# A change to a kernel

A Trainium2 kernel in raw Bass. Each change is traced through the code before it is run; then its result is given, and at the end why.

## The inputs

From the reference program:

~~~python
D_MODEL = 1024
BATCH = 1
SEQ = 256
DEPTH = 2
N_MIXERS = 2
N_A_LAYERS = (DEPTH + 1) // 2
N_B_LAYERS = DEPTH // 2
N_HEADS = 16
HEAD_DIM = 64
N_KV_HEADS = 4
GROUP = N_HEADS // N_KV_HEADS
IDX_HEADS = 8
IDX_DIM = 64
TOPK_MAX = 256
Q_BLOCK = 128
Q_W = N_HEADS * HEAD_DIM
KV_W = N_KV_HEADS * HEAD_DIM
IQ_W = IDX_HEADS * IDX_DIM
DSA_WIDTHS = (Q_W, KV_W, KV_W, IQ_W, IDX_DIM, IDX_HEADS)
DSA_IN = sum(DSA_WIDTHS)
DSA_SPLITS = tuple(int(s) for s in np.cumsum(DSA_WIDTHS)[:-1])
RWKV_HEAD = 64
RWKV_HEADS = D_MODEL // RWKV_HEAD
DECAY_LORA = 64
AAA_LORA = 64
GATE_LORA = 160
GN_EPS = 64e-5
D_FF = 2816
N_MOD = 9
RMS_EPS = 1e-6
kernel_name = "hybrid_dsa_rwkv7_macaron_adaln"
~~~

The reference program's inputs, by name, type and shape:

~~~text
x: float32 [1, 256, 1024]
c: float32 [1, 1024]
ada_w: float32 [2, 1024, 9216]
ada_b: float32 [2, 9216]
ffn_w_gu: float32 [2, 2, 1024, 5632]
ffn_w_down: float32 [2, 2, 2816, 1024]
dsa_w_in: float32 [1, 1024, 2120]
dsa_q_norm: float32 [1, 64]
dsa_k_norm: float32 [1, 64]
dsa_ik_norm: float32 [1, 64]
dsa_w_out: float32 [1, 1024, 1024]
rwkv_mu: float32 [1, 6, 1024]
rwkv_w_rkv: float32 [1, 3, 1024, 1024]
rwkv_w0: float32 [1, 1024]
rwkv_w1: float32 [1, 1024, 64]
rwkv_w2: float32 [1, 64, 1024]
rwkv_a0: float32 [1, 1024]
rwkv_a1: float32 [1, 1024, 64]
rwkv_a2: float32 [1, 64, 1024]
rwkv_g1: float32 [1, 1024, 160]
rwkv_g2: float32 [1, 160, 1024]
rwkv_k_k: float32 [1, 1024]
rwkv_k_a: float32 [1, 1024]
rwkv_r_k: float32 [1, 16, 64]
rwkv_ln_w: float32 [1, 1024]
rwkv_ln_b: float32 [1, 1024]
rwkv_w_out: float32 [1, 1024, 1024]
~~~

## The kernel

This version passes the check below. Parts that the changes do not touch are left out, as marked.

~~~python
import itertools
from contextlib import ExitStack
import concourse.bass as bass
from concourse import mybir
P = 128
F32 = mybir.dt.float32
F32R = mybir.dt.float32r
BF16 = mybir.dt.bfloat16
ALU = mybir.AluOpType
ACT = mybir.ActivationFunctionType
AX = mybir.AxisListType
RMS_EPS = 1e-6
def trunk(nc, a, out):
    SEQ, D = a["x"].shape[1:]
    TT = SEQ // P
    KD = D // P
    FF = a["ffn_w_down"].shape[2]
    FB = 256
    NB = FF // FB
    HD = 64
    QH = a["dsa_w_out"].shape[1] // HD
    KVH = 4
# ... lines 23 to 25 left out
    CH = 32
    NC = SEQ // CH
    RH = a["rwkv_r_k"].shape[1]
    WA, GL = a["rwkv_w1"].shape[2], a["rwkv_g1"].shape[2]
# ... lines 30 to 34 left out
    HALF = 512
# ... lines 36 to 40 left out
    ADA_FRONT = 4
# ... lines 42 to 48 left out
    with ctx:
# ... lines 50 to 55 left out
        def place(name, shape, dt=F32, at=None):
            size = 1
            for n in shape[1:]:
                size *= n
            size *= 2 if dt == BF16 else 4
            start = top["at"] if at is None else at
            t = nc.alloc_sbuf_tensor_at(name, shape, dt, offset=start)
            if at is None:
                top["at"] = -(-(start + size) // 32) * 32
            return t
# ... lines 66 to 72 left out
        h = place("h", [P, TT, D])
# ... lines 74 to 80 stand in the diff
        stat = place("stat", [P, 16])
# ... lines 82 to 84 left out
        cols = place("cols", [P, 6, KD])
        rk_heads = place("rk_heads", [P, KD, 2])
        chunk_decay = place("chunk_decay", [P, KD, NC])
# ... lines 88 to 97 left out
        hid = place("hid", [P, TT, FB])
# ... lines 99 to 101 left out
        xn = place("xn", [P, 2, HALF])
# ... lines 103 to 108 left out
        spare_at = top["at"]
# ... lines 110 to 119 left out
        r0 = mods_at
        K1 = 1024
# ... lines 122 to 124 left out
        uT = place("uT", [P, KD, SEQ], at=dn_at)
        xxT = place("xxT", [P, KD, SEQ], at=dn_at + 8 * K1)
        wa2 = place("wa2", [P, D], at=dn_at + 16 * K1)
# ... lines 128 to 133 left out
        mix_g = place("mix_g", [P, KD, SEQ], at=r0)
# ... lines 135 to 142 stand in the diff
        keep = place("keep", [P, KD * SEQ], at=dn_at + 48 * K1)
        cum = place("cum", [P, KD, SEQ], at=r0 + 8 * K1)
        decay_in = place("decay_in", [P, KD, SEQ], at=dn_at + 48 * K1)
        gain = place("gain", [P, KD, SEQ], at=dn_at)
        decay_before, negT = sigT, sigT
        bT, kdT, rT = aT, gain, decay_in
# ... lines 149 to 151 left out
        v_tok = place("v_tok", [P, TT, D], at=r0)
        r_tok = place("r_tok", [P, TT, HALF], at=dn_at + 28 * K1)
# ... lines 154 to 158 left out
        U = place("U", [P, TT, D], at=raw2_at)
        g2 = place("g2", [P, 2, D], at=gl_at + 24 * K1)
        a_tok = place("a_tok", [P, TT, D], at=gu_at)
        b_tok = place("b_tok", [P, TT, D], at=dn_at + 32 * K1)
        kd_tok = place("kd_tok", [P, TT, D], at=xT_at)
# ... lines 164 to 166 left out
        WT = place("WT", [P, KD, SEQ], at=dn_at + 40 * K1)
        ln = place("ln", [P, 2, D], at=dn_at + 16 * K1)
        late = place("late", [P, TT, D], at=dn_at)
        y_tok = [place("y_tok_0", [P, D], at=dn_at + 8 * K1), place("y_tok_1", [P, D], at=dn_at + 16 * K1)]
        gn_sq = place("gn_sq", [P, D], at=dn_at + 20 * K1)
        S_part = place("S_part", [P, KD, HD], at=dn_at + 24 * K1)
        S = [place("S_0", [P, KD, HD], at=r0 + 16 * K1), place("S_1", [P, KD, HD], at=r0 + 18 * K1)]
# ... lines 174 to 185 left out
        probs = [place("probs_0", [P, 4, SEQ], at=r0), place("probs_1", [P, 4, SEQ], at=r0 + 4 * K1),
                 place("probs_2", [P, 4, SEQ], at=xT_at + 12 * K1)]
# ... lines 188 to 191 left out
        bank = [ctx.enter_context(nc.psum_tensor(f"bank{i}", [P, HALF], F32)) for i in range(8)]
        acc = [[bank[0], bank[1]], [bank[2], bank[3]]]
        G = [bank[4], bank[5]]
        TB = [bank[6], bank[7]]
        consts = sem("consts")
# ... lines 197 to 211 left out
        g_ready = [sem("g_ready_0"), sem("g_ready_1")]
# ... lines 213 to 265 left out
        lora_ready = sem("lora_ready")
        wa_hid_ready = sem("wa_hid_ready")
# ... lines 268 to 286 left out
        wt_out = sem("wt_out")
        u_mm = sem("u_mm")
        u_ready = sem("u_ready")
        s_mm = sem("s_mm")
        s_ready = sem("s_ready")
        ys_ready = sem("ys_ready")
        g_out = sem("g_out")
        pairs_mm = sem("pairs_mm")
        pairs_out = sem("pairs_out")
# ... lines 296 to 301 left out
        proj_out = sem("proj_out")
# ... lines 303 to 311 left out
        zeroed = sem("zeroed")
# ... lines 313 to 319 left out
        DSA_IN = [(2048, DSA_SMALL, lambda t: z_small[:, t, :]), (3 * HALF, HALF, lambda t: z[:, t, 3 * HALF:4 * HALF]),
# ... lines 321 to 323 left out
        GROUPS = [(2, "ik", None, 0), (0, "iq", 0, 0), (1, "iq", 1, 0), (0, "q", 0, 0), (1, "q", 1, 0), (7, "k", 0, 0),
# ... lines 325 to 328 left out
        K_BLOCK, V_BLOCK, R_BLOCK, RWKV_OUT0 = 40, 42, 44, 46
# ... lines 330 to 334 left out
        g_ready_rwkv = sem("g_ready_rwkv")
# ... lines 336 to 343 left out
        def run_blocks(eng, f, step):
            for first, count, loop in blocks_of(f):
# ... lines 346 to 349 left out
                else:
                    with eng.Fori(first, first + count - 1, 2) as b:
                        step(b, first % 2, first < nv)
                        step(b + 1, (first + 1) % 2, first < nv)
        def by_e(x, e):
# ... lines 355 to 360 stand in the diff
        def sbuf_block(t, c):
            return inv[chunk_rows(c), t, :, :]
        block = ctx.enter_context(nc.Block())
        @block.sync
        def _(sp):
            x = a["x"].rearrange("b (t p) d -> p (b t) d", p=P)
            sp.dma_start(ccol[:], a["c"].rearrange("b (k p) -> p (b k)", p=P)).then_inc(c_in, 16)
            sp.wait_ge(consts, 1)
# ... lines 369 to 536 left out
        @block.gpsimd
# ... lines 538 to 548 stand in the diff
                    pool.wait_ge(made, counts[t])
                    own = buf[:, t, t * P:(t + 1) * P]
                    nc.gpsimd.affine_select(out=own, in_=own, compare_op=ALU.is_ge, fill=fill, base=0,
# ... lines 552 to 564 left out
            for c in range(4):
                pool.wait_ge(masks_made, made["masks"] + c)
                rows = chunk_rows(c)
                block_of = masks[rows, :, rows]
                nc.gpsimd.tensor_tensor(chunk_masks[rows, :, :], block_of, block_of, ALU.mult).then_inc(masks_made, 1)
            pool.wait_ge(masks_made, 11)
            causal(relu_used, (2, 6), score, NEG, score_masked)
# ... lines 572 to 578 stand in the diff
            def ada_total(v, spread):
# ... lines 580 to 589 left out
            def front_total(j):
                pe.wait_ge(front_step, sum(KD - n for n in ON_PE[:j + 1]))
                nc.tensor.matmul(TB[j % 2][:], ones[:], front_acc[j % 2], start=False, stop=True).then_inc(ada_sum, 1)
            def ffn_total(f, b):
# ... lines 594 to 596 left out
                nc.tensor.matmul(TB[0][:], ones_r[:], acc_lo[:], start=False, stop=True).then_inc(ada_sum, 1)
            def turn_x(q, parts=range(4)):
                for i in parts:
# ... lines 600 to 606 stand in the diff
                nc.tensor.matmul(out_ap, sta_hi, mov_lo, start=False, stop=False, skip_group_check=True)
                return nc.tensor.matmul(out_ap, sta_lo, mov_hi, start=False, stop=stop, skip_group_check=True)
            def turn_tile(q, t):
# ... lines 610 to 616 stand in the diff
                for k in ks:
# ... lines 618 to 655 left out
            def turn_hidden(ub, half, first=False):
                pe.wait_ge(hid_ready[half], ub + 1)
# ... lines 658 to 664 stand in the diff
                if half == 0:
                    pe.wait_ge(last_ready, f + 1)
                for d in range(2):
                    cols = slice(d * HALF, (d + 1) * HALF)
# ... lines 669 to 738 left out
            def dsa(q):
# ... lines 740 to 747 left out
                def turn_group(g):
# ... lines 749 to 757 left out
                    else:
                        block = IQ if what == "iq" else (Q1 if first else Q0)
                        pe.wait_ge(z_out[t], block + 1)
                        c0 = 3 * HALF if what == "iq" else 0
                        tiles = [z[:, t, c0 + (first + j) * P:c0 + (first + j + 1) * P] for j in range(4)]
# ... lines 763 to 769 stand in the diff
                    keys = (t + 1) * P
# ... lines 771 to 773 left out
                    for j in range(len(even)):
                        for b, hh in ((be, even[j]), (bo, odd[j])):
                            rows = slice(hh % 2 * HD, hh % 2 * HD + HD)
# ... lines 777 to 792 left out
                def turn_probs(j):
                    for e in range(2):
                        pe.wait_ge(probs_ready, 4 * j + 2 * e + 2)
                        if j:
                            pe.wait_ge(probsT_ready, 2 * j - 1 + e)
# ... lines 798 to 804 stand in the diff
                    if j >= 2:
# ... lines 806 to 846 left out
            def rwkv(q):
# ... lines 848 to 861 left out
                    mm.then_inc(lora_ready, 1)
# ... lines 863 to 870 stand in the diff
                    par, half = slot_of(n, i)
                    first = n - n % 2
# ... lines 873 to 875 left out
                    for t in tiles:
                        ts = slice(t * P, (t + 1) * P)
# ... lines 878 to 887 left out
                def some(stream, n):
                    for _ in range(n):
                        next(stream, None)
                def turn_k(d):
                    into = ((bank[0], bank[1]), (bank[2], bank[3])) if d == 0 else ((TB[0], TB[1]), (bank[2], bank[3]))
                    pe.wait_ge(proj_out, 2 * d + 2)
                    pe.wait_ge(kk_normed, 2 * d + 2)
# ... lines 895 to 901 stand in the diff
                    pe.wait_ge(ab_ready, d + 1)
                    for j in range(4):
                        for n in range(NC):
                            for e in range(2):
                                part = (half_of(e), 4 * d + j, chunk_of(n))
                                t, cc = divmod(n, 4)
# ... lines 908 to 935 left out
                def x1(t, into):
                    pe.wait_ge(pairs_out, 2)
                    pe.wait_ge(proj_out, 8)
# ... lines 939 to 942 left out
                def turn_r(d):
                    into = G if d == 0 else bank[2:4]
# ... lines 945 to 951 stand in the diff
                pe.wait_ge(wa_hid_ready, 1)
# ... lines 953 to 956 left out
                pe.wait_ge(wa_hid_ready, 2)
# ... lines 958 to 990 left out
                srcs = [negT, kdT, bT]
                ring = TB + bank[0:2]
                def turn_tok(i):
                    what, t, d = i // 4, i // 2 % 2, i % 2
                    if i >= 4:
                        pe.wait_ge(tok_out, i - 3)
                    else:
# ... lines 998 to 1004 stand in the diff
# ... lines 1005 to 1010 left out
                def pairs(t, into):
                    for j in range(KD):
                        for cc in range(4):
                            for i, sta in enumerate((bT, kdT)):
                                for e in range(2):
                                    part = (half_of(e), j, chunk_of(4 * t + cc))
                                    mm = nc.tensor.matmul(into[e][chunk_of(cc), (2 * j + i) * CH:(2 * j + i + 1) * CH],
                                                          sta[part], rT[part], start=True, stop=True,
                                                          tile_position=(e * HD, cc * CH))
# ... lines 1020 to 1023 left out
                pairs_stream = itertools.chain(pairs(0, G), pairs(1, bank[2:4]))
                for i in range(6, 12):
                    turn_tok(i)
# ... lines 1027 to 1061 stand in the diff
                    for k in range(KD):
                        mm = nc.tensor.matmul(TB[0][:, t * RH + 2 * k:t * RH + 2 * k + 2],
# ... lines 1064 to 1070 left out
                def wt(t, into):
                    for j in range(KD):
                        for cc, dst in into:
                            rows = chunk_of(cc)
                            for e in range(2):
                                hh = 2 * j + e
                                mm = nc.tensor.matmul(dst[half_of(e), j * CH:(j + 1) * CH], a_tok[rows, t, hs(hh)],
                                                      inv[rows, t, hh, :], start=True, stop=True,
                                                      tile_position=(cc * CH, e * HD))
                            if j == KD - 1:
                                mm.then_inc(wt_ready, 1)
                u0(0)
                pe.wait_ge(pairs_out, 6)
                pe.wait_ge(bonus_out, 1)
# ... lines 1085 to 1134 stand in the diff
            pe.wait_ge(consts, 6)
# ... lines 1136 to 1146 left out
        def _(act):
# ... lines 1148 to 1218 left out
                def projected(i, t):
                    act.wait_ge(g_ready[t], DSA_BLOCK0 + i + 1)
                    nc.scalar.copy(DSA_IN[i][2](t), G[t][:, 0:DSA_IN[i][1]]).then_inc(z_out[t], 1)
                    if i >= KV:
                        act.wait_ge(z_out[t], i + 1)
                        dst, src = ((k_sq[:, t, :], z[:, t, 2 * HALF:2 * HALF + KVH * HD]) if i == KV else
                                    (q_sq[i - Q0][:, t, :], z[:, t, (i - Q0) * HALF:(i - Q0 + 1) * HALF]))
                        nc.scalar.activation(dst, src, ACT.Square).then_inc(squared, 1)
# ... lines 1227 to 1322 left out
            def rwkv(q):
# ... lines 1324 to 1335 left out
                def round_mix(m, halves=range(2)):
                    for half in halves:
                        ks = slice(4 * half, 4 * half + 4)
                        act.wait_ge(mix_ready, KD + (1, 4, 5)[m])
                        if m != MIX_K:
                            if half == 0:
                                act.wait_ge(half_done, 2 * m)
                            else:
                                act.wait_ge(g_ready[1], K_BLOCK + 2 * m)
                        nc.scalar.copy(xT_hi[:, ks, :], mixes[m][:, ks, :]).then_inc(mix_hi_ready, 1)
                def projected(n, banks, dst):
# ... lines 1347 to 1355 stand in the diff
                        nc.scalar.activation(dst[:, m, :], bank[m // 2][:, m % 2 * SEQ:(m % 2 + 1) * SEQ],
                                             ACT.Sigmoid, bias=cols[:, e, m:m + 1]).then_inc(wa_out, 1)
# ... lines 1358 to 1379 left out
                turned_tile(q, 1, plain=True)
# ... lines 1381 to 1392 stand in the diff
                nc.scalar.activation(decay_in[:], cum[:], ACT.Exp, scale=-DECAY).then_inc(decay_out, 1)
# ... lines 1394 to 1397 left out
                round_half(V_BLOCK, 0)
# ... lines 1399 to 1406 stand in the diff
                kk_roots(1)
                round_half(V_BLOCK + 1, 0)
# ... lines 1409 to 1420 stand in the diff
                def x1_to_U(t, banks):
# ... lines 1422 to 1451 left out
                def wt_out_of(c, src):
                    act.wait_ge(wt_ready, c + 1)
                    nc.scalar.copy(WT[:, :, c * CH:(c + 1) * CH], src[:, 0:KD * CH].rearrange("p (j c) -> p j c", c=CH)
                                   ).then_inc(wt_out, 1)
# ... lines 1456 to 1460 left out
                def y_squares(t):
                    for e in range(2):
                        act.wait_ge(gn_step, 2 * t + e + 1)
                        nc.scalar.activation(by_e(gn_sq[:], e), by_e(y_tok[t][:], e), ACT.Square).then_inc(y_squared, 1)
                def y_root(t):
                    act.wait_ge(var_ready, t + 1)
                    nc.scalar.activation(rstat[:, 64 + t * RH:64 + (t + 1) * RH], rstat[:, 32 + t * RH:32 + (t + 1) * RH],
                                         ACT.Sqrt).then_inc(root_ready, 1)
# ... lines 1469 to 1483 stand in the diff
                        act.wait_ge(ys_ready, 1)
# ... lines 1485 to 1585 left out
        def _(dve):
            count = {"step": 0, "root": 0}
            def chain(ins):
                count["step"] += 1
                ins.then_inc(dve_step, 1)
                dve.wait_ge(dve_step, count["step"])
# ... lines 1592 to 1714 left out
            def mixer_residual(q, t, n0, between=None):
                for d in range(2):
# ... lines 1717 to 1723 left out
                    nc.vector.tensor_tensor(h[:, t, cols], h[:, t, cols], xn[:, d], ALU.add).then_inc(h_ready, 1)
            def rwkv(q):
                def rest_half(n, i):
                    par, half = slot_of(n, i)
                    ks = slice(4 * half, 4 * half + 4)
                    dve.wait_ge(hi_ready[i], n + 1)
# ... lines 1730 to 1748 stand in the diff
                                                             in1=uT[:, k, :], op0=ALU.mult, op1=ALU.add)
                        if each or k == KD - 1:
                            ins.then_inc(mix_ready, 1)
# ... lines 1752 to 1805 left out
                def rp_masked(t):
                    for e in range(2):
# ... lines 1808 to 1811 left out
                        nc.vector.tensor_tensor(dst.rearrange("p j (a c) -> p j a c", a=2),
                                                src[:].rearrange("p (j a c) -> p j a c", a=2, c=CH), mask, ALU.mult
                                                ).then_inc(pairs_out, 1)
                def r_scaled(d):
                    for t in range(TT):
                        src = (G, bank[2:4])[d][t]
                        dve.wait_ge(turned, 8 + 6 * d + t + 1)
                        ins = nc.vector.tensor_tensor(part_of(rT, d, t), four(src), part_of(decay_in, d, t), ALU.mult)
                    ins.then_inc(r_ready, 1)
                mix_in(3, mix_w, True)
# ... lines 1822 to 1830 stand in the diff
                dve.wait_ge(cum_ready, 1)
                nc.vector.tensor_tensor(decay_before[:], cum[:], sigT[:], ALU.subtract).then_inc(cum_ready, 1)
# ... lines 1833 to 1836 left out
                dve.wait_ge(ln_in, 16)
# ... lines 1838 to 1844 stand in the diff
                    ins = nc.vector.tensor_scalar(gain[:, k, :], aT[:, k, :], cols[:, 3, k:k + 1], cols[:, 5, k:k + 1],
                                                  ALU.mult, ALU.add)
# ... lines 1847 to 1943 left out
                def rest_quarter(i, k0):
# ... lines 1945 to 1951 left out
                    if k0:
                        ins.then_inc(split[i], 1)
                def y_centred(e):
                    ye = by_e(y_tok[0][:], e)
                    mean = each_head(rstat_of(96, 0)).rearrange("p (j e) c -> p j e c", e=2)[:, :, e, :]
                    nc.vector.tensor_tensor(ye, ye, mean, ALU.subtract).then_inc(gn_step, 1)
                late_start(0)
                late_start(1)
# ... lines 1960 to 1969 stand in the diff
                        late_gate(0)
                    elif c == 2:
# ... lines 1972 to 1974 left out
                    elif c == 5:
                        y_centred(0)
# ... lines 1977 to 1988 stand in the diff
# ... lines 1989 to 2003 left out
                for d in range(2):
# ... lines 2005 to 2011 stand in the diff
# ... lines 2012 to 2264 left out
~~~

## The check

Each version is built for the chip and then run in the instruction-level simulator with its race detector on. The run must end, and the outputs must be finite and agree with the reference within bounds. A version can fail by a data race, a semaphore race, a deadlock, NaN or inf, wrong values, a read of memory that it has not written, or a refusal by the build. The simulator fills memory that was never written with NaN and refuses most reads of bytes that still belong to an earlier tile.

## Change 1, to the kernel above

~~~diff
--- before.py
+++ after.py
@@ -74,7 +74,7 @@
         xT_at = top["at"]
         xT_hi = place("xT_hi", [P, KD, SEQ], F32R)
         xT_lo = place("xT_lo", [P, KD, SEQ], F32R)
-        ident = place("ident", [P, P])
+        ident = place("ident", [P, P + 64])
         ones = place("ones", [P, P])
         ccol = place("ccol", [P, KD])
         cact = place("cact", [P, KD])
@@ -135,8 +135,8 @@
         mix_v = place("mix_v", [P, KD, SEQ], at=gu_at + 24 * K1)
         mix_r = place("mix_r", [P, KD, SEQ], at=gl_at + 24 * K1)
         mixes = [mix_k, mix_v, mix_r]
-        hid_wa = place("hid_wa", [P, SEQ], at=r0 + 16 * K1)
-        hid_g = place("hid_g", [P, 2, SEQ], at=r0 + 17 * K1)
+        hid_wa = place("hid_wa", [P, TT, P + HD], at=r0 + 16 * K1)
+        hid_g = place("hid_g", [P, 2, TT, P + HD], at=r0 + 16 * K1)
         kk_junk = place("kk_junk", [P, 8, HD], BF16, at=r0 + 19 * K1)
         sigT = place("sigT", [P, KD, SEQ], at=dn_at + 32 * K1)
         aT = place("aT", [P, KD, SEQ], at=dn_at + 40 * K1)
@@ -355,6 +355,14 @@
             return x.rearrange("p (j e c) -> p j e c", e=2, c=HD)[:, :, e, :]
         def chunk_rows(c):
             return slice(c * CH, (c + 1) * CH)
+        def place_of(j, cc):
+            return (cc + 2 * (j % 2)) % 4
+        def turned_by(j):
+            return slice(j % 2 * HD, j % 2 * HD + P)
+        def by_parity(x, o):
+            return x.rearrange("p (j o c) -> p j o c", o=2, c=P)[:, :, o, :]
+        def by_head_pair(x, e, o):
+            return x.rearrange("p (j o e c) -> p j o e c", o=2, e=2, c=HD)[:, :, o, e, :]
         def dram_block(i, t, c):
             rows = slice((4 * t + c) * RH, (4 * t + c + 1) * RH)
             return inv_dram[i][rows, :].rearrange("h (s u) -> s h u", s=CH)
@@ -538,11 +546,11 @@
         def _(pool):
             nc.gpsimd.memset(front_bias[:], 0.0).then_inc(consts, 1)
             nc.gpsimd.memset(stat[:, 8:9], RMS_EPS).then_inc(consts, 1)
-            nc.gpsimd.memset(ident[:], 0.0).then_inc(consts, 1)
+            nc.gpsimd.memset(ident[:, 0:P], 0.0).then_inc(consts, 1)
             nc.gpsimd.memset(ones[:], 1.0).then_inc(consts, 1)
             nc.gpsimd.memset(ada_bias[:], 0.0).then_inc(consts, 1)
             pool.wait_ge(consts, 5)
-            nc.gpsimd.affine_select(out=ident[:], in_=ident[:], compare_op=ALU.not_equal, fill=1.0, base=0,
+            nc.gpsimd.affine_select(out=ident[:, 0:P], in_=ident[:, 0:P], compare_op=ALU.not_equal, fill=1.0, base=0,
                                     pattern=[[-1, P]], channel_multiplier=1).then_inc(consts, 1)
             def causal(made, counts, buf, fill, masked):
                 for t in range(TT):
@@ -572,7 +580,7 @@
             causal(offset_ready, (1, 2), offset, HIDDEN, offset_masked)
             pool.wait_ge(mix_split, 2)
             nc.gpsimd.memset(keep[:], 1.0).then_inc(zeroed, 1)
-            pool.wait_ge(zeroed, 5)
+            pool.wait_ge(zeroed, 4)
             nc.gpsimd.memset(keep[:].rearrange("p (n c) -> p n c", c=CH)[:, :, 0:1], 0.0).then_inc(zeroed, 1)
         @block.tensor
         def _(pe):
@@ -600,7 +608,7 @@
                     pe.wait_ge(xn_ready, 4 * q + i + 1)
                     for k in range(4):
                         mm = nc.tensor.transpose(bank[4 + i][:, k * P:(k + 1) * P], xn[:, i % 2, k * P:(k + 1) * P],
-                                                 ident[:])
+                                                 ident[:, 0:P])
                     mm.then_inc(xn_turned, 1)
             def products(out_ap, sta_hi, sta_lo, mov_hi, mov_lo, start, stop):
                 nc.tensor.matmul(out_ap, sta_hi, mov_hi, start=start, stop=False, skip_group_check=True)
@@ -610,7 +618,7 @@
                 for d in range(2):
                     pe.wait_ge(xn_ready, 4 * q + 2 * t + d + 1)
                     for k in range(4):
-                        mm = nc.tensor.transpose(bank[2 * t + d][:, k * P:(k + 1) * P], xn[:, d, k * P:(k + 1) * P], ident[:])
+                        mm = nc.tensor.transpose(bank[2 * t + d][:, k * P:(k + 1) * P], xn[:, d, k * P:(k + 1) * P], ident[:, 0:P])
                     mm.then_inc(xn_turned, 1)
             def gate_up(n, par, half, width=HALF, ks=range(KD), g=None, split_k=None):
                 tok = slice(half * P, (half + 1) * P)
@@ -658,7 +666,7 @@
                 if not first:
                     pe.wait_ge(hT_ready[half], ub)
                 for t in range(2):
-                    mm = nc.tensor.transpose(TB[half][:, t * P:(t + 1) * P], hid[:, half, t * P:(t + 1) * P], ident[:])
+                    mm = nc.tensor.transpose(TB[half][:, t * P:(t + 1) * P], hid[:, half, t * P:(t + 1) * P], ident[:, 0:P])
                 mm.then_inc(t_ready[half], 1)
             def down_last(f, half):
                 pe.wait_ge(hT_ready[half], f * NB + NB)
@@ -763,7 +771,7 @@
                         if what == "q":
                             pe.wait_ge(relu_ready, {0: 3, 1: 4, 2: 6, 3: 5}[b])
                     for j, tile in enumerate(tiles):
-                        mm = nc.tensor.transpose(bank[b][:, j * P:(j + 1) * P], tile, ident[:])
+                        mm = nc.tensor.transpose(bank[b][:, j * P:(j + 1) * P], tile, ident[:, 0:P])
                     mm.then_inc(group_turned, 1)
                 def score_pair(i):
                     (be, t, even), (bo, _, odd) = SCORES[i], SCORES[i + 1]
@@ -798,7 +806,7 @@
                         for t in range(TT):
                             for k in range(t + 1):
                                 mm = nc.tensor.transpose(bank[4 + e][:, (t + k) * P:(t + k + 1) * P],
-                                                         probs[j % 3][:, 2 * e + t, k * P:(k + 1) * P], ident[:])
+                                                         probs[j % 3][:, 2 * e + t, k * P:(k + 1) * P], ident[:, 0:P])
                         mm.then_inc(probs_turned, 1)
                 def attend(j):
                     pe.wait_ge(probsT_ready, 2 * j + 2)
@@ -863,8 +871,9 @@
                 def lora_out(e):
                     rows = slice(e * WA, (e + 1) * WA)
                     for m in range(KD):
-                        mm = nc.tensor.matmul(bank[m // 2][:, m % 2 * SEQ:(m % 2 + 1) * SEQ],
-                                              wa2[rows, m * P:(m + 1) * P], hid_wa[rows, :], start=True, stop=True)
+                        mm = nc.tensor.matmul(bank[m // 2][:, m % 2 * SEQ:(m % 2 + 1) * SEQ].rearrange("p (t c) -> p t c", t=TT),
+                                              wa2[rows, m * P:(m + 1) * P], hid_wa[rows, :, turned_by(m)],
+                                              start=True, stop=True)
                         if m % 2:
                             mm.then_inc(wa_ready, 1)
                 def project(n, i, out, tiles=range(TT), also=None):
@@ -895,7 +904,8 @@
                     for dst, src in zip(into, (kk_toks[d], k_toks[d])):
                         for t in range(TT):
                             for j in range(4):
-                                mm = nc.tensor.transpose(dst[t][:, j * P:(j + 1) * P], src[:, t, j * P:(j + 1) * P], ident[:])
+                                mm = nc.tensor.transpose(dst[t][:, j * P:(j + 1) * P], src[:, t, j * P:(j + 1) * P],
+                                                         ident[:, turned_by(j)])
                             mm.then_inc(turned, 1)
                 def ba(d):
                     into = (bank[0], bank[1]) if d == 0 else TB
@@ -945,7 +955,8 @@
                     pe.wait_ge(proj_out, 10 + 2 * d)
                     for t in range(TT):
                         for j in range(4):
-                            mm = nc.tensor.transpose(into[t][:, j * P:(j + 1) * P], r_tok[:, t, j * P:(j + 1) * P], ident[:])
+                            mm = nc.tensor.transpose(into[t][:, j * P:(j + 1) * P], r_tok[:, t, j * P:(j + 1) * P],
+                                                     ident[:, turned_by(j)])
                         mm.then_inc(turned, 1)
                 lora_in(0)
                 pe.wait_ge(lora2_in, 2 * 16)
@@ -998,7 +1009,7 @@
                         pe.wait_ge(x1_out, i + 1)
                     for j in range(4):
                         mm = nc.tensor.transpose(ring[i % 4][:, j * P:(j + 1) * P],
-                                                 srcs[what][:, 4 * d + j, t * P:(t + 1) * P], ident[:])
+                                                 srcs[what][:, 4 * d + j, t * P:(t + 1) * P], ident[:, 0:P])
                     mm.then_inc(turned, 1)
                 turn_tok(0)
                 turn_tok(1)
@@ -1027,35 +1038,35 @@
                     some(pairs_stream, 16)
                 pe.wait_ge(lora1_in, 5 * 16)
                 for t in range(TT):
-                    ts = slice(t * P, (t + 1) * P)
                     for d in range(2):
                         ds = slice(d * HALF, (d + 1) * HALF)
                         pe.wait_ge(tok_out, 9 + 2 * t + d)
-                        nc.tensor.matmul(ring[2 * t + d][:], hid_g[:, 0, ts], g2[:, 0, ds], start=True, stop=False)
-                        some(pairs_stream, 20)
-                        mm = nc.tensor.matmul(ring[2 * t + d][:], hid_g[0:GL - P, 1, ts], g2[0:GL - P, 1, ds],
-                                              start=False, stop=True)
-                        mm.then_inc(g_ready_rwkv, 1)
-                        some(pairs_stream, 20)
-                def state_update(c, sta, values, out_bank, first):
+                        for rows, a in ((slice(0, P), 0), (slice(0, GL - P), 1)):
+                            for o in range(2):
+                                mm = nc.tensor.matmul(by_parity(ring[2 * t + d][:], o), hid_g[rows, a, t, turned_by(o)],
+                                                      by_parity(g2[rows, a, ds], o), start=not a and not o, stop=a == 1,
+                                                      skip_group_check=True)
+                            if a:
+                                mm.then_inc(g_ready_rwkv, 1)
+                            some(pairs_stream, 20)
+                in_turn = [(e, 2 * jj + (a + e) % 2) for a in range(2) for jj in range(KD // 2) for e in range(2)]
+                def state_update(c, sta, values, first):
                     t, cc = divmod(c, 4)
-                    rows = chunk_of(cc)
-                    for hh in range(RH):
-                        e, j = hh % 2, hh // 2
-                        mm = nc.tensor.matmul(out_bank[e * HD:(e + 1) * HD, j * HD:(j + 1) * HD],
-                                              sta[rows, t, hs(hh)], values[rows, t, hs(hh)],
-                                              start=first and j == 0, stop=not first, skip_group_check=True,
-                                              tile_position=(cc * CH, e * HD))
+                    for e, j in in_turn:
+                        at = place_of(j, cc)
+                        c0 = j // 2 * HD
+                        mm = nc.tensor.matmul(bank[2 + j % 2][e * HD:(e + 1) * HD, c0:c0 + HD],
+                                              sta[chunk_of(at), t, hs(2 * j + e)], values[chunk_of(at), t, hs(2 * j + e)],
+                                              start=first and j < 2, stop=not first, skip_group_check=True,
+                                              tile_position=(at * CH, e * HD))
                     return mm
                 def outputs(t, what, values, into, es=range(2), first=False):
                     for _, _, mm in by_chunk(lambda rows, hh: rp[t][rows, hh, what, :],
                                              lambda rows, hh: values[rows, t, hs(hh)], into, es, first):
                         pass
                     return mm
-                ys = [G, [bank[3], bank[0]]]
+                ys = [G, [bank[1], bank[0]]]
                 u0s = [bank[0:2], TB]
-                pe.wait_ge(pairs_out, 4)
-                outputs(0, 1, v_tok, ys[0], first=True)
                 pe.wait_ge(g_out, 4)
                 pe.wait_ge(rk_ready, 1)
                 for t in range(TT):
@@ -1085,50 +1096,45 @@
                 wt(0, list(enumerate(bank[2:4] + TB)))
                 pe.wait_ge(wt_out, 4)
                 u0(1)
-                wt(1, [(0, bank[2]), (1, bank[3])])
+                wt(1, list(enumerate(bank[2:4] + G)))
                 for c in range(NC):
                     t, cc = divmod(c, 4)
-                    rows, ts = chunk_of(cc), chunk_of(c)
+                    def with_state(into, sta, done=None):
+                        for i, (e, j) in enumerate(in_turn):
+                            at = place_of(j, cc)
+                            mm = nc.tensor.matmul(into[e][chunk_of(at), j * HD:(j + 1) * HD],
+                                                  sta[half_of(e), j, chunk_of(4 * t + at)], S[c % 2][half_of(e), j, :],
+                                                  start=False, stop=True, skip_group_check=True,
+                                                  tile_position=(e * HD, at * CH))
+                            if done is not None and i >= RH - 2:
+                                mm.then_inc(done, 1)
                     if c:
                         pe.wait_ge(s_ready, c)
-                        for j in range(KD):
-                            for e in range(2):
-                                mm = nc.tensor.matmul(u0s[t][e][rows, j * HD:(j + 1) * HD], WT[half_of(e), j, ts],
-                                                      S[c % 2][half_of(e), j, :], start=False, stop=True,
-                                                      skip_group_check=True, tile_position=(e * HD, cc * CH))
-                                if j == KD - 1:
-                                    mm.then_inc(u_mm, 1)
+                        with_state(u0s[t], WT, u_mm)
                     if c == 0:
-                        pe.wait_ge(wt_out, 5)
+                        pe.wait_ge(wt_out, 6)
                     if c < NC - 1:
-                        state_update(c, kd_tok, v_tok, bank[2], True)
+                        state_update(c, kd_tok, v_tok, True)
                     pe.wait_ge(u_ready, 2 * c + 2)
                     if c < NC - 1:
-                        state_update(c, b_tok, U, bank[2], False).then_inc(s_mm, 1)
+                        state_update(c, b_tok, U, False).then_inc(s_mm, 1)
                     if c:
-                        for j in range(KD):
-                            for e in range(2):
-                                nc.tensor.matmul(ys[t][e][rows, j * HD:(j + 1) * HD], rT[half_of(e), j, ts],
-                                                 S[c % 2][half_of(e), j, :], start=False, stop=True,
-                                                 skip_group_check=True, tile_position=(e * HD, cc * CH))
-                    if c < 2:
-                        pe.wait_ge(wt_out, 6 + c)
-                        wt(1, [(2 + c, bank[3])])
-                    elif c == 2:
+                        with_state(ys[t], rT)
+                    if c == 0:
                         pe.wait_ge(wt_out, 8)
-                        outputs(1, 1, v_tok, ys[1], range(0, 1), True)
+                        outputs(0, 1, v_tok, ys[0], first=True)
                     elif c == 3:
-                        outputs(1, 1, v_tok, ys[1], range(1, 2), True)
-                        outputs(0, 0, U, ys[0], range(0, 1))
+                        outputs(1, 1, v_tok, ys[1], first=True)
                     elif c == 4:
-                        outputs(0, 0, U, ys[0], range(1, 2)).then_inc(ys_ready, 1)
+                        outputs(0, 0, U, ys[0]).then_inc(ys_ready, 1)
                 outputs(1, 0, U, ys[1]).then_inc(ys_ready, 1)
                 def turn_y(t, into):
                     for d in range(2):
                         pe.wait_ge(m_ready[t], d + 1)
                         for k in range(4):
                             mm = nc.tensor.transpose(into[d][:, k * P:(k + 1) * P],
-                                                     y_tok[t][:, (4 * d + k) * P:(4 * d + k + 1) * P], ident[:])
+                                                     y_tok[t][:, (4 * d + k) * P:(4 * d + k + 1) * P],
+                                                     ident[:, turned_by(k)])
                         mm.then_inc(turned, 1)
                 turn_y(0, G)
                 mixer_out(q, RWKV_OUT0, 1, m_split, lambda: turn_y(1, bank[1:3]))
@@ -1347,9 +1353,20 @@
                     for t in range(TT):
                         act.wait_ge(g_ready[t], n + 1)
                         nc.scalar.copy(dst(t), banks[t][:]).then_inc(proj_out, 1)
+                def values_out(n, banks, d):
+                    for t in range(TT):
+                        dst = v_tok[:, t, d * HALF:(d + 1) * HALF]
+                        act.wait_ge(g_ready[t], n + 1)
+                        nc.scalar.copy(by_parity(dst, 0), by_parity(banks[t][:], 0))
+                        for g in range(2):
+                            to, src = slice(g * HD, (g + 1) * HD), slice((1 - g) * HD, (2 - g) * HD)
+                            ins = nc.scalar.copy(by_parity(dst, 1)[to], by_parity(banks[t][:], 1)[src])
+                        ins.then_inc(proj_out, 1)
                 def lora_hidden(i, dst, src, fn):
                     act.wait_ge(lora_ready, i + 1)
-                    nc.scalar.activation(dst, src, fn).then_inc(wa_hid_ready, 1)
+                    by_tile = src.rearrange("p (t c) -> p t c", t=TT)
+                    nc.scalar.activation(dst[:, :, 0:P], by_tile, fn)
+                    nc.scalar.activation(dst[:, :, P:P + HD], by_tile[:, :, 0:HD], fn).then_inc(wa_hid_ready, 1)
                 def lora_sigmoid(e, dst):
                     for m in range(KD):
                         act.wait_ge(wa_ready, 4 * e + m // 2 + 1)
@@ -1381,12 +1398,12 @@
                 act.wait_ge(g_ready[1], K_BLOCK)
                 nc.scalar.activation(stat[:, 9:10], stat[:, 8:9], ACT.Tanh)
                 round_half(K_BLOCK + 1, 0)
-                lora_hidden(0, hid_wa[0:WA, :], TB[0][0:WA, 0:SEQ], ACT.Tanh)
+                lora_hidden(0, hid_wa[0:WA], TB[0][0:WA, 0:SEQ], ACT.Tanh)
                 round_mix(MIX_K)
                 act.wait_ge(rwkv_in, 10 * 16)
                 lora_sigmoid(0, sigT)
                 round_half(K_BLOCK + 1, 1)
-                lora_hidden(1, hid_wa[P - WA:P, :], TB[1][P - WA:P, 0:SEQ], ACT.Copy)
+                lora_hidden(1, hid_wa[P - WA:P], TB[1][P - WA:P, 0:SEQ], ACT.Copy)
                 projected(K_BLOCK, G, lambda t: k_toks[0][:, t, :])
                 lora_sigmoid(1, aT)
                 act.wait_ge(cum_ready, 1)
@@ -1399,8 +1416,8 @@
                 kk_squares(0)
                 kk_roots(0)
                 round_half(V_BLOCK, 1)
-                lora_hidden(2, hid_g[:, 0, :], G[0][:, 0:SEQ], ACT.Sigmoid)
-                lora_hidden(3, hid_g[0:GL - P, 1, :], G[1][0:GL - P, 0:SEQ], ACT.Sigmoid)
+                lora_hidden(2, hid_g[:, 0], G[0][:, 0:SEQ], ACT.Sigmoid)
+                lora_hidden(3, hid_g[0:GL - P, 1], G[1][0:GL - P, 0:SEQ], ACT.Sigmoid)
                 projected(K_BLOCK + 1, TB, lambda t: k_toks[1][:, t, :])
                 round_mix(MIX_V)
                 kk_squares(1)
@@ -1409,12 +1426,12 @@
                 round_half(V_BLOCK + 1, 1)
                 save_inverse()
                 act.wait_ge(turned, 8)
-                projected(V_BLOCK, G, lambda t: v_tok[:, t, 0:HALF])
+                values_out(V_BLOCK, G, 0)
                 round_half(R_BLOCK, 0)
                 round_half(R_BLOCK, 1)
                 round_mix(MIX_R, range(0, 1))
                 round_mix(MIX_R, range(1, 2))
-                projected(V_BLOCK + 1, bank[2:4], lambda t: v_tok[:, t, HALF:D])
+                values_out(V_BLOCK + 1, bank[2:4], 1)
                 round_half(R_BLOCK + 1, 0)
                 act.wait_ge(kk_made, 4)
                 projected(R_BLOCK, G, lambda t: r_tok[:, t, :])
@@ -1469,15 +1486,15 @@
                 u0s = [bank[0:2], TB]
                 for c in range(NC):
                     t, cc = divmod(c, 4)
-                    rows = chunk_rows(cc)
                     act.wait_ge(u_mm, 2 * c + 2)
-                    nc.scalar.copy(by_e(U[rows, t, :], 1), u0s[t][1][rows, :].rearrange("p (j c) -> p j c", c=HD)
-                                   ).then_inc(u_ready, 1)
+                    for o in range(2):
+                        rows = chunk_rows(place_of(o, cc))
+                        ins = nc.scalar.copy(by_head_pair(U[rows, t, :], 1, o),
+                                             u0s[t][1][rows, :].rearrange("p (j o c) -> p j o c", o=2, c=HD)[:, :, o, :])
+                    ins.then_inc(u_ready, 1)
                     if c == 0:
-                        for cc, src in enumerate(bank[2:4] + TB + bank[2:4]):
-                            wt_out_of(cc, src)
-                    if c < 2:
-                        wt_out_of(6 + c, bank[3])
+                        for at, src in enumerate(bank[2:4] + TB + bank[2:4] + G):
+                            wt_out_of(at, src)
                     if c == 3:
                         round_block(RWKV_OUT0 + 1, 0, free=True, halves=range(0, 1))
                     elif c == 4:
@@ -1730,19 +1747,12 @@
                     nc.vector.tensor_tensor(gu_lo[:, par, ks, :], raw[:, i, :].rearrange("p (k c) -> p k c", k=4),
                                             gu_hi[:, par, ks, :].bitcast(F32), ALU.subtract).then_inc(split[i], 1)
                 dve.wait_ge(rwkv_in, 10 * 16)
-                chain(nc.vector.memset(rk_heads[:], 0.0))
-                for e in range(2):
-                    rows = slice(e * HD, (e + 1) * HD)
-                    nc.vector.tensor_copy(rk_heads[rows, :, e], cols[rows, 4, :]).then_inc(zeroed, 1)
-                chain(nc.vector.tensor_scalar(cols[:, 5, :], cols[:, 3, :], -1.0, 1.0, ALU.mult, ALU.add))
                 dve.wait_ge(h_ready, 4 * q)
                 scaled(q, 1, 4)
                 normed(q, 1, 3)
                 dve.wait_ge(uT_ready, 4)
-                nc.vector.tensor_tensor(xxT[:, :, 1:SEQ], uT[:, :, 0:SEQ - 1], uT[:, :, 1:SEQ], ALU.subtract
-                                        ).then_inc(zeroed, 1)
                 nc.vector.tensor_scalar(xxT[:, :, 0:1], uT[:, :, 0:1], -1.0, None, ALU.mult).then_inc(zeroed, 1)
-                dve.wait_ge(zeroed, 4)
+                chain(nc.vector.tensor_tensor(xxT[:, :, 1:SEQ], uT[:, :, 0:SEQ - 1], uT[:, :, 1:SEQ], ALU.subtract))
                 def mix_in(i, dst, each=False):
                     for k in range(KD):
                         ins = nc.vector.scalar_tensor_tensor(out=dst[:, k, :], in0=xxT[:, k, :], scalar=mu[:, i, k:k + 1],
@@ -1822,9 +1832,15 @@
                 mix_in(1, mix_k)
                 rest_of_mix(MIX_K)
                 mix_in(4, mix_a)
+                chain(nc.vector.memset(rk_heads[:], 0.0))
+                for e in range(2):
+                    rows = slice(e * HD, (e + 1) * HD)
+                    nc.vector.tensor_copy(rk_heads[rows, :, e], cols[rows, 4, :]).then_inc(zeroed, 1)
+                chain(nc.vector.tensor_scalar(cols[:, 5, :], cols[:, 3, :], -1.0, 1.0, ALU.mult, ALU.add))
+                chain(nc.vector.tensor_copy(ident[:, P:P + HD], ident[:, 0:HD]))
                 rest_half(K_BLOCK + 1, 0)
                 dve.wait_ge(wa_out, KD)
-                dve.wait_ge(zeroed, 6)
+                dve.wait_ge(zeroed, 5)
                 nc.vector.tensor_tensor_scan(cum[:].rearrange("p k c -> p (k c)"), keep[:],
                                              sigT[:].rearrange("p k c -> p (k c)"), 0.0, ALU.mult, ALU.add
                                              ).then_inc(cum_ready, 1)
@@ -1838,7 +1854,13 @@
                 kk_scaled(0)
                 mix_in(0, mix_r)
                 dve.wait_ge(decay_out, 1)
-                nc.vector.tensor_copy(chunk_decay[:], decay_in[:].rearrange("p k (n c) -> p k n c", c=CH)[:, :, :, CH - 1])
+                ends = lambda o: decay_in[:].rearrange("p (k o) (t g u c) -> p k o t g u c", o=2, t=TT, g=2, u=2
+                                                       )[:, :, o, :, :, :, CH - 1]
+                into = lambda o: chunk_decay[:].rearrange("p (k o) (t g u) -> p k o t g u", o=2, t=TT, g=2)[:, :, o]
+                for t in range(TT):
+                    nc.vector.tensor_copy(into(0)[:, :, t], ends(0)[:, :, t])
+                    for g in range(2):
+                        nc.vector.tensor_copy(into(1)[:, :, t, g], ends(1)[:, :, t, 1 - g])
                 dve.wait_ge(wa_out, 2 * KD)
                 dve.wait_ge(mix_ready, KD + 5)
                 for k in range(KD):
@@ -1960,10 +1982,12 @@
                 rest_of_block(RWKV_OUT0, 1, halves=range(1, 2))
                 for c in range(NC):
                     t, cc = divmod(c, 4)
-                    rows = chunk_rows(cc)
                     dve.wait_ge(u_mm, 2 * c + 1)
-                    nc.vector.tensor_copy(by_e(U[rows, t, :], 0), u0s[t][0][rows, :].rearrange("p (j c) -> p j c", c=HD)
-                                          ).then_inc(u_ready, 1)
+                    for o in range(2):
+                        rows = chunk_rows(place_of(o, cc))
+                        ins = nc.vector.tensor_copy(by_head_pair(U[rows, t, :], 0, o),
+                                                    u0s[t][0][rows, :].rearrange("p (j o c) -> p j o c", o=2, c=HD)[:, :, o, :])
+                    ins.then_inc(u_ready, 1)
                     if c == 0:
                         late_shift(0)
                     elif c == 1:
@@ -1977,12 +2001,16 @@
                     elif c == 6:
                         y_var(0)
                     if c < NC - 1:
-                        added = bank[2][:].rearrange("p (j c) -> p j c", c=HD)
                         dve.wait_ge(s_mm, c + 1)
-                        if c:
-                            chain(nc.vector.tensor_tensor(S_part[:], S[c % 2][:], added, ALU.add))
-                            added = S_part[:]
-                        nc.vector.tensor_tensor(S[(c + 1) % 2][:], added,
+                        for o in range(2):
+                            added = bank[2 + o][:, 0:KD // 2 * HD].rearrange("p (j c) -> p j c", c=HD)
+                            of_o = lambda x: x.rearrange("p (j o) c -> p j o c", o=2)[:, :, o, :]
+                            if c:
+                                ins = nc.vector.tensor_tensor(of_o(S_part[:]), of_o(S[c % 2][:]), added, ALU.add)
+                            else:
+                                ins = nc.vector.tensor_copy(of_o(S_part[:]), added)
+                        chain(ins)
+                        nc.vector.tensor_tensor(S[(c + 1) % 2][:], S_part[:],
                                                 chunk_decay[:, :, c:c + 1].broadcast_to([P, KD, HD]), ALU.mult
                                                 ).then_inc(s_ready, 1)
                         dve.wait_ge(s_ready, c + 1)
@@ -2005,7 +2033,7 @@
                     y_scaled(0, d)
                 dve.wait_ge(ys_ready, 2)
                 mean = rstat_of(96, 1).rearrange("p (j e) -> p j e", e=2)
-                y_banks = [bank[3], bank[0]]
+                y_banks = [bank[1], bank[0]]
                 for e in range(2):
                     ins = nc.vector.tensor_reduce(mean[:, :, e], y_banks[e][:].rearrange("p (j c) -> p j c", c=HD), AX.X, ALU.add)
                 chain(ins)
~~~

### Trace

1. The diff, in order.
- `ident` grows to 192 columns.
- `hid_wa` and `hid_g` become [.., TT, 192], both at r0+16K.
- New helpers: `place_of`, `turned_by`, `by_parity`, `by_head_pair`.
- Pool: `ident[:, 0:P]`, and the `zeroed` wait goes from 5 to 4.
- PE: plain transposes use `ident[:, 0:P]`; `turn_k`, `turn_r` and `turn_y` use `turned_by`.
- `lora_out` reads turned tokens, and the gate product is split by parity.
- `state_update` moves to banks 2 and 3, `ys[1]` to banks 1 and 0, and `wt(1)` to banks 2, 3 and G.
- The first `outputs(0, 1, ...)` moves into c == 0.
- ACT: `values_out`, a two-part `lora_hidden`, a U copy in two parts, and a new WT list.
- DVE: `rk_heads` and `cols` 5 move later, `ident` gets its tail, `chunk_decay` is permuted, and U and S are handled by parity.

2. Does the turned identity give what the rest expects? `out = in.T @ identity`. Columns 64..191 hold identity columns 64..127, then 0..63, so output column n takes token (n+64)%128. For odd j, chunk cc lands at (cc+2)%4, which is `place_of(1, cc)`. It is a permutation, and the Trainium skill describes the operation as this product. `turned_by` of an odd index ends at 192, inside `ident`.

3. Who writes `ident[:, 128:192]`? DVE does: `chain(nc.vector.tensor_copy(ident[:, P:P + HD], ident[:, 0:HD]))`, placed after `mix_in(4)`. Its source is Pool's affine_select, signalled through `consts`. PE waits for 6 before its transposes, and DVE has waited for `uT_ready` 4, data downstream of turned tiles. The first reader is `turn_k(0)`, behind `kk_normed` 2. The printed lines place `kk_scaled(0)` after the copy on DVE; the increment itself is left out. The program order on DVE closes this as far as it is printed.

4. Sizes. `hid_wa` is 2·192·4 = 1536 bytes, r0+16K to 17.5K. `hid_g` is 3072 bytes, 16K to 19K, ending where `kk_junk` begins. Does writing `hid_g` destroy `hid_wa` too early? ACT runs `lora_sigmoid(1, aT)` first, whose last wait is `wa_ready` 4+3+1 = 8, reached by the last matmul of `lora_out(1)`. The reads are therefore finished. S_1 (18K to 20K) is written after `s_mm` 1, behind the gate matmuls; the skill says MATMULs complete in program order.

5. `lora_hidden` writes columns 0..127, then 128..191 from tokens 0..63. Both are ACT instructions, and the second carries the increment on a strict FIFO engine. `turned_by(1)` reads tokens 64..127, 0..63. The output bank slice has 2·128 = 256 columns, equal to the moving shape.

6. The count of `zeroed`: the xxT column gives 1, `rk_heads` 2, the first keep memset 1, so 4; the second memset gives 5. Pool's wait for 4 needs all four earlier increments, whichever order they come in. DVE's wait for 5 needs all five. Is xxT covered now that the wait for 4 is gone? The column instruction precedes the chained tensor_tensor on the same queue, and `chain` waits for the later one. DVE reaches the `rk_heads` copies without any `zeroed` wait, so no cycle forms.

7. Tokens through the middle. sigT and aT are turned for odd k. The scan resets every 32 columns, so moving whole chunks is harmless. `chunk_decay` for odd k maps real (t, g, u) from position (t, 1-g, u), matching `place_of`. Its pieces are at most partition plus k, g, u, inside four dimensions. `turn_tok` keeps positions; pairs, inverse and WT work chunk by position. `values_out` sends rows 64..127 to 0..63 and back for odd 128-blocks, starting at legal 0 and 64, and keeps one `proj_out` increment per t.

8. Gate product: o = 0 covers columns 0..127 and 256..383, o = 1 the others. `start=not a and not o` is set once, on a=0, o=0, which clears the bits of the whole bank; a=0, o=1 then finds clear bits and overwrites, and a=1 adds. Interleaved pairs go to G and banks 2 and 3, while `ring` is TB and banks 0 and 1. The loop name `a` shadows the input dictionary inside `rwkv` on PE only, and no printed line there uses the dictionary. Two `some(..., 20)` calls per (t, d) remain.

9. `state_update`: `in_turn` begins (0,0),(1,1),(0,2),(1,3) and ends (0,7),(1,6). At c = 0, even j use row tile 0 in bank 2, odd j row tile 2 in bank 3, so one bank never sees two row tiles in one update. Starts fall on j<2: (0,0), (1,1), (0,1), (1,0), each the first in its bank and half. Columns reach 3·64+63 = 255, and DVE reads 0:256. At c = 5, bank 2 has tile 1 and bank 3 tile 3. The last update is c = 6.

10. Is bank 2 or 3 overwritten under a reader? At c = 0 PE waits for `wt_out` 6, so both WT chunks 4 and 5 have left them. Later trips wait for `s_ready` c, which follows DVE's reads through the chain. S_part is now also written at c = 0; all its printed readers follow the chain. The tenants of dn_at+24K in left-out lines cannot be checked.

11. `wt(1)` writes G for chunks 6 and 7. Pairs in G were evacuated by `pairs_out` 6. `outputs(0, 1, ...)` at c == 0 waits for `wt_out` 8, after ACT reads both G banks. ACT's list has 8 entries, in `wt_ready` order; it copies U first, needing only `u_mm` 2. PE needs no `s_ready` there, so no deadlock.

12. `with_state`: `done` fires at i = 14 (e = 0) and 15 (e = 1), so `u_mm` 2c+1 covers DVE's bank and 2c+2 ACT's. U rows are copied at `place_of(o, cc)`. `ys[1]` takes banks 1 and 0 at c = 3 after `u_ready` 8, when u0s[0] has been read; c = 7 ends with the sum in those banks, and DVE's `y_banks` names them in the same order.

13. Does the output stage use bank 1 while ys[1] is in it? `turn_y(1, bank[1:3])` waits for `m_ready[1]`, which needs y_tok_1, made from both banks. Where `mixer_out` puts tile 0 is left out; the old ys[1] left bank 1 free then, so this is the one residual doubt. `turn_y` turns odd blocks back, so normal token order returns before the projection.

14. Weighing: no certain fault on any printed line. The riskiest new accesses are G for `wt(1)`, closed by `pe.wait_ge(wt_out, 8)`, and the shared `hid_wa`/`hid_g` bytes, closed by `wa_ready` 8. The left-out bank choice of `mixer_out` leaves a small chance of a race. The forecast is a pass.

Verdict before the run: it passes the check (chance of passing: 77 in 100).

### Result

The version passed the check. It also gave the right result on a Trainium2 chip.

## Why change 1 passed

A near version failed with a data race:

~~~text
RaceCondition: Single-core race (core 0)
WRITE(hid_wa_103) without proper synchronization with prior op WRITE(mix_k_97) which is DVE instruction #871, but this WRITE is only synchronized with DVE instructions through #870.
Prior Instruction I-10007 : DVE TensorScalarPtr out=[dt.float32@mix_k_97_set:[[2048, 128], [1, 256]]] in=[dt.float32@xxT_92_set:[[2048, 128], [1, 256]], dt.float32@mu_63_set+8:[[48, 128], [1, 1]], dt.float32@uT_91_set:[[2048, 128], [1, 256]]] op0=AluOpType.mult reverse0=False op1=AluOpType.add reverse1=False apply_transpose=False is_tensor_scalar_addr=False is_scalar_tensor_tensor=True is_tensor_tensor_scan=False negate_second_output=False 
[cut]
~~~

From that version to this one:

~~~diff
--- before.py
+++ after.py
@@ -136,5 +136,5 @@
         mix_r = place("mix_r", [P, KD, SEQ], at=gl_at + 24 * K1)
         mixes = [mix_k, mix_v, mix_r]
-        hid_wa = place("hid_wa", [P, TT, P + HD], at=spare_at)
+        hid_wa = place("hid_wa", [P, TT, P + HD], at=r0 + 16 * K1)
         hid_g = place("hid_g", [P, 2, TT, P + HD], at=r0 + 16 * K1)
         kk_junk = place("kk_junk", [P, 8, HD], BF16, at=r0 + 19 * K1)
@@ -581,5 +581,5 @@
             pool.wait_ge(mix_split, 2)
             nc.gpsimd.memset(keep[:], 1.0).then_inc(zeroed, 1)
-            pool.wait_ge(zeroed, 5)
+            pool.wait_ge(zeroed, 4)
             nc.gpsimd.memset(keep[:].rearrange("p (n c) -> p n c", c=CH)[:, :, 0:1], 0.0).then_inc(zeroed, 1)
         @block.tensor
@@ -1841,5 +1841,5 @@
                 rest_half(K_BLOCK + 1, 0)
                 dve.wait_ge(wa_out, KD)
-                dve.wait_ge(zeroed, 6)
+                dve.wait_ge(zeroed, 5)
                 nc.vector.tensor_tensor_scan(cum[:].rearrange("p k c -> p (k c)"), keep[:],
                                              sigT[:].rearrange("p k c -> p (k c)"), 0.0, ALU.mult, ALU.add
~~~

The easiest place to break was where the enlarged `hid_wa` lies. It grew to `[P, TT, P + HD]`, 1536 bytes a partition, and needs bytes that no live buffer holds. The line that keeps it right is `hid_wa = place("hid_wa", [P, TT, P + HD], at=r0 + 16 * K1)`.

The near version had `at=spare_at`. Its message names WRITE(hid_wa) against DVE instruction #871, which writes `mix_k` at the start of its row, the k = 0 step of `mix_in(1, mix_k)`. The `hid_wa` write was ordered only through #870, so the two shared bytes with nothing between them. That `mix_k` lies at `spare_at` is likely; its line is not printed. The unnamed writer of `hid_wa` is likely ACT's `lora_hidden(0, ...)`. The other two differing lines lower the `zeroed` waits from 5 and 6 to 4 and 5, the counts that the printed increments reach; they mend another fault than the one in this message.

At r0+16K the enlarged buffer shares bytes with `hid_g` and S_0 instead. DVE first writes S_0 at c = 1, after `s_mm` 2 and after its own earlier wait for `wa_out` 16. ACT writes `hid_g` only after `lora_sigmoid(1, aT)`, whose last wait is `wa_ready` 4·1 + 7//2 + 1 = 8. `lora_out` increments on odd m, four per call, so 8 means every read of `hid_wa` is done.

The deciding rule, two writes to the same bytes by different engines need synchronization between them, comes from the message; the Trainium skill's overview also calls unsynchronised access a hazard.

The trace in hindsight. The forecast was right. Step 4 decided it: it put both buffers at r0+16K and closed the overlap with `wa_ready` 8, which recounts. 

Step 4 compared the new place with `hid_g`, `kk_junk` and S_1 but not with S_0, which starts at the same address, and never with `mix_k`, the buffer in the near version's message; the placement of `mix_k` is left out. Steps 3, 10, 11 and 13 rested partly on left-out lines: the `kk_normed` increment, the tenants of dn_at+24K, the meaning of `pairs_out` 6, and the banks in `mixer_out`. The passing run settles these doubts for the simulator, and the separate chip run gave the right result.

To carry over. When a change enlarges a scratch buffer placed at a fixed address, list every live buffer on the new bytes, and for each one find the wait or explicit drain that orders its last access before the first write.
